# A change to a kernel

A Trainium2 kernel in Tile. Each change is traced through the code before it is run; then its result is given, and at the end why.

## The inputs

From the reference program:

~~~python
D_MODEL = 1024
BATCH = 1
SEQ = 512
DEPTH = 2
DEC_BATCH = 1
DEC_SEQ = 512
PAST_LEN = 128
RET_WIDTH = D_MODEL // 2
RET_HEADS = 4
RET_HEAD_DIM = RET_WIDTH // RET_HEADS
HY_WIDTH = D_MODEL // 4
POOL_WIDTH = D_MODEL // 4
POOL_GROUPS = 4
POOL_GROUP_DIM = POOL_WIDTH // POOL_GROUPS
POOL_WINDOWS = (2, 4, 8, 16)
IN_WIDTH = 4 * RET_WIDTH + 3 * HY_WIDTH + POOL_WIDTH
CHUNK = 128
ROPE_THETA = 10000.0
HY_ORDER = 2
HY_EMB_BANDS = 16
HY_EMB_DIM = 1 + 2 * HY_EMB_BANDS
HY_FILTER_HIDDEN = 64
HY_MIN_DECAY = math.log(1e-2) / 1.5
HY_MAX_DECAY = math.log(1e-2) / 0.3
D_FF = 2816
PLE_DIM = 256
EPS = 1e-6
kernel_name = "hybrid_retention_hyena_pool_encoder"
~~~

The reference program's inputs, by name, type and shape:

~~~text
x_prompt: float32 [1, 512, 1024]
x_sample: float32 [1, 512, 1024]
p_prompt: float32 [2, 1, 512, 256]
p_sample: float32 [2, 1, 512, 256]
norm_mix: float32 [2, 1024]
w_in: float32 [2, 1024, 3072]
ret_decay_fwd: float32 [2, 4]
ret_decay_bwd: float32 [2, 4]
ret_gn: float32 [2, 512]
hy_short_conv: float32 [2, 3, 768]
hy_w1: float32 [2, 33, 64]
hy_b1: float32 [2, 64]
hy_freq: float32 [2, 64]
hy_w2: float32 [2, 64, 64]
hy_b2: float32 [2, 64]
hy_w3: float32 [2, 64, 1024]
hy_bias: float32 [2, 2, 256]
pool_w: float32 [2, 4, 64, 64]
pool_scale: float32 [2, 256]
w_out: float32 [2, 1024, 1024]
norm_ffn: float32 [2, 1024]
ffn_w_up: float32 [2, 1024, 5632]
ffn_conv: float32 [2, 3, 2816]
ffn_w_down: float32 [2, 2816, 1024]
ple_w: float32 [2, 256, 1024]
ple_gate_w: float32 [2, 1024, 1024]
ple_norm: float32 [2, 1024]
norm_final: float32 [1024]
~~~

## The kernel

This version passes the check below. Parts that the changes do not touch are left out, as marked.

~~~python
from contextlib import ExitStack
import numpy as np
import concourse.bass as bass
import concourse.tile as tile
from concourse import mybir
from concourse._compat import with_exitstack
F32 = mybir.dt.float32
F16 = mybir.dt.float16
ACTF = mybir.ActivationFunctionType
ALU = mybir.AluOpType
PSUM = bass.MemoryType.PSUM
DRAM = bass.MemoryType.DRAM
T = 512
DM = 1024
NB = DM // 128
DEPTH = 2
HEADS = 4
DFF = 2816
NPAIR = DFF // 128
PARTS = [(0, 6), (6, 12), (12, 18), (18, 22)]
JOINT = 3
HYW = 256
EPS = 1e-6
WS = 64.0
QS = 8.0
PS = 8.0
VS = 4.0
MIXS = 16.0
FFS = 8.0
RS = 64.0
KS = 16384.0
LAG = 5
PLAIN = 3
LOOSE = {"fg": 2, "fu": 2, "o7": 1, "s7": 1, "q0": 1}
SOON = 100
GATED = 8
START = (5.0, 14.0, 3.0)
EARLY = "pl1"
FILTERS = (("r", 0), ("n", 0), ("i", 0), ("i", 1), ("r", 2), ("r", 3), ("i", 2), ("i", 3), ("r", 1))
LAT = {
    "cs": (0.9, 8.0),
    "h": (0.0, 8.0),
    "hb": (0.0, 13.0),
    "pool": (0.0, 15.0),
    "fold": (0.0, 7.0),
    "tok": (0.9, 4.0),
# ... lines 47 to 50 left out
    "ov": (2.6, 5.0),
    "mixr": (0.0, 7.5),
    "x": (0, 3.0),
    "act": (0, 2.5),
    "xs": (0.0, 1.5),
    "e": (0.0, 3.0),
    "xf": (0.0, 4.0),
    "xfb": (0.0, 9.0),
    "tot": (7.0, 8.0),
    "rec": (2.0, 0.0),
    "recip": (8.5, 4.0),
    "pace": (0.0, 2.0),
    "sin": (14.0, 17.0),
}
AHEAD = 21.0
WBUFS = 9
RBUFS = 4
V_NMIX, V_NFFN, V_PLE, V_GN, V_HYC, V_FC, V_PSC, V_LGF, V_LGB, V_END = 0, 8, 16, 24, 28, 46, 112, 114, 118, 122
def tile_order():
    names = ["v00", "v01", "v10", "v11"]
    for h, more in enumerate((["hy0", "hy1", "hy2", "hy3"], ["hy4", "hy5", "pl0"], ["pl1"], [])):
        names += [f"q{h}", f"k{h}", f"g{h}"] + more
    names += [f"o{m}" for m in range(NB)]
    for j in range(PLAIN):
        names += [f"fg{j}", f"fu{j}"]
    tiles, steps = list(names), list(names)
    for j in range(PLAIN, NPAIR):
        tiles += [f"fg{j}", f"fu{j}"]
        seven = [f"f{j}.{q}" for q in range(7)]
        if j == PLAIN:
            steps += seven
        else:
            last = steps.pop(cut)
            steps[cut:cut] = [seven[0], last, seven[1], seven[2]]
            steps += seven[3:]
        cut = len(steps) - 1
        for t, (a, b) in enumerate(PARTS):
            if j == b - 1 and t < JOINT:
                tiles += [f"e{x}{t}_{i}" for i in range(NB // 2) for x in "ab"]
                for i in range(NB // 2 + 1):
                    now, old = ([f"e{t}_{k}.{q}" for q in range(7)] for k in (i, i - 1))
                    if i == 0:
                        steps += now[:5]
                    elif i < NB // 2:
                        steps += [now[0], old[5], now[1], now[2], old[6], now[3], now[4]]
                    else:
                        steps += old[5:]
            elif j == b - 1:
                ds = [f"d{t}_{m}" for m in range(NB)]
                tiles += ds
                steps += ds
    more = ["p0", "p1"] + [f"s{m}" for m in range(NB)]
    return tiles + more, steps + more
def step_time(name):
    if name[0] == "e":
        a, b = PARTS[int(name[1])]
        return 0.3225 * (b - a)
    if "." in name:
        return 2.58
    if name[0] == "d":
        a, b = PARTS[int(name[1])]
        return 1.29 * (b - a)
    return 10.3
TILES, STEPS = tile_order()
TILE_AT = {n: i for i, n in enumerate(TILES)}
STEP_AT = {n: i for i, n in enumerate(STEPS)}
NT, NS = len(TILES), len(STEPS)
class Trunk:
    def __init__(self, ctx, tc, io, dbg=None, depth=DEPTH):
        self.tc, self.nc, self.io, self.dbg, self.depth = tc, tc.nc, io, dbg or {}, depth
        pool = lambda name, bufs, **k: ctx.enter_context(tc.tile_pool(name=name, bufs=bufs, **k))
        self.cp = pool("const", 1)
        self.wr = pool("wraw", RBUFS)
        self.wp = pool("wsplit", WBUFS)
        self.gp = pool("gen", 70)
        self.pp = pool("pad", 4)
        self.dp = pool("decay", 2)
        self.sp = pool("stat", 12)
        self.ps = pool("psum", 8, space=PSUM)
        self.dr = pool("dram", 1, space=DRAM)
        self.wt = {}
        self.plan_weights()
    def g(self, shape=(128, T), dt=F32, name="g"):
        return self.gp.tile(list(shape), dt, tag="g", name=name)
    def bank(self, shape=(128, T), dt=F32, name="ps"):
        return self.ps.tile(list(shape), dt, tag="ps", name=name)
    def act(self, out, in_, func=ACTF.Copy, **k):
        return self.nc.scalar.activation(out=out, in_=in_, func=func, **k)
    def stt(self, out, in0, scalar, in1, op0=ALU.mult, op1=ALU.add):
        return self.nc.vector.scalar_tensor_tensor(out=out, in0=in0, scalar=scalar, in1=in1, op0=op0, op1=op1)
    def tt(self, out, in0, in1, op, eng=None):
        return (eng or self.nc.vector).tensor_tensor(out=out, in0=in0, in1=in1, op=op)
    def ts(self, out, in0, s1, s2=None, op0=ALU.mult, op1=None, eng=None):
        k = {} if op1 is None else {"op1": op1}
        return (eng or self.nc.vector).tensor_scalar(out=out, in0=in0, scalar1=s1, scalar2=s2, op0=op0, **k)
    def load(self, out, in_):
        self.nc.sync.dma_start(out=out, in_=in_)
    def store(self, out, in_):
        self.nc.scalar.dma_start(out=out, in_=in_)
    def split(self, hi, lo, src, scale=1.0, eng=None):
        self.act(hi, src, scale=scale)
        if isinstance(scale, float) and scale == 1.0:
            self.tt(lo, src, hi, ALU.subtract, eng)
        else:
            self.stt(lo, src, scale, hi, ALU.mult, ALU.subtract)
    def dump(self, name, ap):
        if name in self.dbg:
            self.nc.sync.dma_start(out=self.dbg[name], in_=ap)
    def plan_weights(self):
        self.raws, self.pieces, self.need, self.at = [], [], [], []
        clock, wants = 0.0, []
        for i in range(self.depth * NS):
            l, name = divmod(i, NS)
            name = STEPS[name]
            j, _, q = name.partition(".")
            if not q:
# ... lines 167 to 169 left out
            else:
                if q == "0":
                    self.raws += [(l, r) for r in self.raw_names(j)]
                    self.pieces += [(self.piece_pair, l, j, k) for k in range(4)]
                wants.append((self.piece_pair, l, j, (0, 2, 2, 3, 3, 3, 3)[int(q)]))
            self.at.append(clock)
            clock += step_time(name)
        where = {p[1:]: k for k, p in enumerate(self.pieces)}
        for w in wants:
            self.need.append(max(self.need[-1:] + [where[w[1:]] + 1]))
        self.first = None
        self.wnext = self.lnext = self.freed = 0
        self.live, self.rawt = [], {}
    def room(self):
        here = min(self.pos)
        self.live = [u for u in self.live if u >= here]
        return len(self.live) < WBUFS
    def prep(self, i):
        while self.wnext < self.need[i]:
            assert self.room()
            self.piece()
        k = i
        while k + 1 < len(self.at):
            frm = min(self.pos) if "." in STEPS[(k + 1) % NS] else i
            if self.at[k + 1] > self.at[frm] + AHEAD:
                break
            k += 1
        while self.wnext < self.need[k] and self.room():
            self.piece()
    def piece(self):
        p = self.pieces[self.wnext]
        if self.first is not None and self.wnext < GATED:
            with self.tc.issue_after(self.first.ins):
                p[0](*p[1:])
        else:
            p[0](*p[1:])
        self.wnext += 1
        self.load_raws()
    def wtile(self, l, last):
        self.live.append(l * NS + STEP_AT[last])
        return self.wp.tile([128, 2, 1024], F16, tag="wspl", name="wspl")
    def width(self, name):
        if name[0] not in "de":
            return 1024
        a, b = PARTS[int(name[1 if name[0] == "d" else 2])]
        return (b - a) * 128
    def raw_names(self, j):
        return ("fg" + j[1:], "fu" + j[1:]) if j[0] == "f" else ("ea" + j[1:], "eb" + j[1:])
    def load_raws(self, ahead=RBUFS):
        while self.lnext < min(self.freed + ahead, len(self.raws)):
            l, name = self.raws[self.lnext]
            n = self.width(name)
            raw = self.wr.tile([128, 1024], F32, tag="wraw", name="wraw")
            self.load(raw[:, :n], self.io["w"][l * NT + TILE_AT[name]][:, :n])
            self.rawt[l, name] = raw
            self.lnext += 1
    def piece_tile(self, l, name):
        n = self.width(name)
        raw = self.rawt.pop((l, name))
        spl = self.wtile(l, name)
        if 2 <= self.wnext < GATED:
            self.act(raw[:, :n], raw[:, :n], scale=WS)
            self.split(spl[:, 0, :n], spl[:, 1, :n], raw[:, :n], 1.0, self.nc.gpsimd)
        else:
            self.split(spl[:, 0, :n], spl[:, 1, :n], raw[:, :n], WS)
        self.wt[l, name] = spl
        self.freed += 1
    def piece_pair(self, l, j, k):
        names, gq = self.raw_names(j), self.nc.gpsimd
        g, u = (self.rawt[l, n] for n in names)
        n = self.width(names[0]) // 2
        a11, a12, a21, a22 = g[:, 0:n], g[:, n:2 * n], u[:, 0:n], u[:, n:2 * n]
        if k == 2:
            self.tt(a22, a21, a22, ALU.add, gq)
            self.tt(a21, a11, a21, ALU.subtract, gq)
        elif k == 3:
            self.tt(a11, a22, a11, ALU.subtract, gq)
            self.tt(a12, a12, a11, ALU.subtract, gq)
        src, qs = ((g, (0, 2)), (a22, (6,)), (u, (5, 1)), (g, (3, 4)))[k]
        w, c = self.wtile(l, f"{j}.{(2, 6, 5, 4)[k]}"), len(qs) * n
        self.split(w[:, 0, 0:c], w[:, 1, 0:c], src[:, 0:c], WS)
        for i, q in enumerate(qs):
            self.wt[l, f"{j}.{q}"] = w[:, :, i * n:(i + 1) * n]
        if k == 3:
            self.freed += 2
            for n in names:
                del self.rawt[l, n]
    def weight(self, l, name, *ss):
        i = l * NS + STEP_AT[name]
        for s in ss:
            self.pos[s] = i
        self.prep(i)
        return self.wt[l, name]
    def mm3(self, out, w, xs, n=8, order=None):
        order = list(order or range(n))
        wv = w[:, :, 0:n * 128].rearrange("p l (k f) -> p l k f", k=n)
        for i, kb in enumerate(order):
            first, last = i == 0, i == len(order) - 1
            x = xs[kb]
            self.nc.tensor.matmul(out, wv[:, 0, kb, :], x[:, 0], start=first, stop=False)
            self.nc.tensor.matmul(out, wv[:, 0, kb, :], x[:, 1], start=False, stop=False)
            self.nc.tensor.matmul(out, wv[:, 1, kb, :], x[:, 0], start=False, stop=last)
    def pass3(self, out, lh, ll, rh, rl, first, last):
        self.nc.tensor.matmul(out, lh, rh, start=first, stop=False)
        self.nc.tensor.matmul(out, lh, rl, start=False, stop=False)
        self.nc.tensor.matmul(out, ll, rh, start=False, stop=last)
    def rsqrt(self, src, n, scale):
        st = lambda nm: self.sp.tile([128, 16], F32, tag="st", name=nm)[:, :n]
        t, y = st("t"), st("y")
        self.ts(t, src, scale, EPS, ALU.mult, ALU.add)
        self.tt(y, t, self.mhalf[:, :n], ALU.pow, self.nc.gpsimd)
        return y
    def sumsq(self, acc, x, scale=1.0, eng=None):
        sq = self.g(name="sq")
        self.act(sq, x, ACTF.Square, scale=scale)
        if acc is None:
            return sq
        new = self.g(name="acc")
        self.tt(new, acc, sq, ALU.add, eng)
        return new
    def load_first(self):
        nc, cp, io = self.nc, self.cp, self.io
        self.ident = cp.tile([128, 128], F32, name="ident")
        self.ident16 = cp.tile([128, 128], F16, name="ident16")
        self.ones = cp.tile([128, 128], F32, name="ones")
        nc.vector.memset(self.ones, 1.0)
        self.mhalf = cp.tile([128, 4], F32, name="mhalf")
        nc.vector.memset(self.mhalf, -0.5)
        self.load(self.ident, io["ident"])
        nc.vector.tensor_copy(self.ident16, self.ident)
        self.identr = cp.tile([128, 128], F16, name="identr")
        self.ts(self.identr, self.ident, 1.0 / RS)
        self.vec = [cp.tile([128, V_END], F32, name=f"vec{l}") for l in range(self.depth)]
        self.load(self.vec[0], io["vec"][0])
        self.rope = cp.tile([128, 2, T], F32, name="rope")
    def consts(self):
        nc, cp, io = self.nc, self.cp, self.io
        self.fcw, self.hcw, self.pscale, self.gns = [], [], [], []
        for l in range(1, self.depth):
            self.load(self.vec[l], io["vec"][l])
        for l in range(self.depth):
            v = self.vec[l]
            f = cp.tile([128, 108], F32, name=f"scaled{l}")
            self.ts(f[:, 0:18], v[:, V_HYC:V_HYC + 18], 1.0 / WS)
            self.ts(f[:, 18:84], v[:, V_FC:V_FC + 66], 1.0 / WS)
            self.ts(f[:, 84:86], v[:, V_PSC:V_PSC + 2], MIXS)
            self.ts(f[:, 86:90], v[:, V_GN:V_GN + 4], MIXS / (PS * VS))
            self.hcw.append(f[:, 0:18])
            self.fcw.append(f[:, 18:84])
            self.pscale.append(f[:, 84:86])
            self.gns.append(f[:, 86:90])
        self.nfin = cp.tile([128, NB], F32, name="nfin")
        self.load(self.nfin, io["nfin"])
        self.ddec = self.dr.tile([self.depth, HEADS, 128, 896], F32, name="ddec")
        self.ksp = self.dr.tile([9, 128, T], F32, name="ksp")
        self.xsp = self.dr.tile([2, NB, 128, T], F32, name="xsp")
    def log_sigmoid(self, out, x, n):
        st = lambda nm: self.sp.tile([128, 16], F32, tag="st", name=nm)[:, :n]
        ax, y, s, z, p = st("ax"), st("yy"), st("ss"), st("zz"), st("pp")
        self.ts(ax, x, -1.0)
        self.tt(ax, ax, x, ALU.min)
# ... lines 331 to 343 left out
    def decay_thread(self, l, ev):
        nc, io = self.nc, self.io
        dpm = [[self.g(name="dpm")[:, 0:448] for _ in range(2)] for _ in range(2)]
        for c in range(2):
            for k in range(2):
                self.load(dpm[c][k], io["dpm"][:, k, c * 448:(c + 1) * 448])
        lg = self.cp.tile([128, 8], F32, name=f"lg{l}")
        self.log_sigmoid(lg, self.vec[l][:, V_LGF:V_LGF + 8], 8)
        yield 0.0, 4.0
        for h in range(HEADS):
            for c in range(2):
                d = self.g(name="dect")[:, 0:448]
                self.ts(d, dpm[c][1], lg[:, 4 + h:5 + h])
                self.stt(d, dpm[c][0], lg[:, h:h + 1], d)
                self.act(d, d, ACTF.Exp)
                self.store(out=self.ddec[l, h][:, c * 448:(c + 1) * 448], in_=d)
# ... lines 360 to 375 left out
    def filter_thread(self, l, ev):
        nc, io = self.nc, self.io
# ... lines 378 to 408 left out
        S = [self.g([128, 2, HYW], name=f"fs{j}") for j in range(4)]
        D = [self.g([128, 2, HYW], name=f"fd{j}") for j in range(4)]
# ... lines 411 to 454 left out
        S = D = tot = X = dst = None
# ... lines 456 to 493 left out
    def take_filters(self, kh):
        self.kr = [kh["r", k] for k in range(4)]
        self.kd = [kh["i", k] for k in range(4)]
        self.kn = kh["n", 0]
    def conv3(self, p, w, j, n):
        c = self.g(name="conv")
        self.act(c, p, ACTF.Copy, scale=w[:, n + j:n + j + 1])
        self.stt(c[:, 1:T], p[:, 0:T - 1], w[:, j:j + 1], c[:, 1:T])
        self.stt(c[:, 0:T - 1], p[:, 1:T], w[:, 2 * n + j:2 * n + j + 1], c[:, 0:T - 1])
        return c
    def fold(self, c):
        ab = self.g([128, 2, 256], name="ab")
        self.tt(ab[:, 0], c[:, 0:256], c[:, 511:255:-1], ALU.add)
        self.tt(ab[:, 1], c[:, 0:256], c[:, 511:255:-1], ALU.subtract)
        s = self.g([128, 2, 2, 256], F16, name="abs")
        self.split(s[:, 0], s[:, 1], ab)
        return s
# ... lines 511 to 549 left out
    def inverse(self, y, cb):
# ... lines 551 to 563 left out
        out = self.g(name="yv")
        self.stt(out[:, 0:256], p[:, 0], 1.0 / 512, qs, ALU.mult, ALU.add)
        self.stt(out[:, 511:255:-1], p[:, 0], 1.0 / 512, qs, ALU.mult, ALU.subtract)
        return out
    def load_dft(self, l):
        if l > 0:
            kh = {}
            for i, key in enumerate(FILTERS):
                kh[key] = self.g(name="khat")
                self.load(kh[key], self.ksp[i])
            self.take_filters(kh)
        self.fwd, self.inv = [], []
        for i in range(4):
            f = self.g([128, 2, 2, 256], F16, name="fwd")
            self.load(f, self.io["dft_f"][i])
            self.fwd.append(f)
        for i in range(4):
            f = self.g([128, 2, 2, 256], F16, name="inv")
            self.load(f, self.io["dft_i"][i])
            self.inv.append(f)
    def pooling(self, p, b, rc):
        nc = self.nc
        gq = nc.gpsimd
        pad = lambda nm: self.pp.tile([128, 528], F32, tag="pad", name=nm)
        u = pad("pu")
        gq.memset(u[:, 0:8], 0.0)
        gq.memset(u[:, 520:528], 0.0)
        self.act(u[:, 8:520], p, scale=1.0 / WS)
        w2 = pad("pw2")
        self.tt(w2[:, 1:528], u[:, 0:527], u[:, 1:528], ALU.add, gq)
        w4 = pad("pw4")
        self.tt(w4[:, 2:527], w2[:, 1:526], w2[:, 3:528], ALU.add, gq)
        lo, hi = w2, w4
        if b == 1:
            w8 = pad("pw8")
            self.tt(w8[:, 4:525], w4[:, 2:523], w4[:, 6:527], ALU.add, gq)
            self.tt(w2[64:128, 8:520], w8[64:128, 4:516], w8[64:128, 12:524], ALU.add, gq)
            lo, hi = w8, w2
        m = self.g(name="pm")
        self.tt(m[0:64, :], lo[0:64, 8:520], rc[0:64, :], ALU.mult, gq)
        self.tt(m[64:128, :], hi[64:128, 8:520], rc[64:128, :], ALU.mult, gq)
        self.tt(m, m, u[:, 8:520], ALU.subtract, gq)
        return m
    def rotate(self, p):
        sw = self.g(name="sw")
        self.act(sw[0:64, :], p[64:128, :])
        self.act(sw[64:128, :], p[0:64, :])
        t = self.g(name="rt")
        self.tt(t, p, self.rope[:, 0], ALU.mult)
        self.tt(sw, sw, self.rope[:, 1], ALU.mult, self.nc.gpsimd)
        self.tt(t, t, sw, ALU.add, self.nc.gpsimd)
        r = self.g([128, 2, T], F16, name="qk")
        self.split(r[:, 0], r[:, 1], t)
        return r
    def values(self, l, hf, h, s, tp, out):
        wa, wb = self.weight(l, f"v{hf}0", s), self.weight(l, f"v{hf}1", s)
        wv = [w.rearrange("p l (k f) -> p l k f", k=4) for w in (wa, wb)]
        p = self.bank([128, 2, 256], name="vp")
        for i in range(2):
            tok = slice((tp * 2 + i) * 128, (tp * 2 + i + 1) * 128)
            for kb in range(8):
                w = wv[kb // 4]
                self.pass3(p[:, i], h[kb][:, 0, tok], h[kb][:, 1, tok], w[:, 0, kb % 4], w[:, 1, kb % 4], kb == 0, kb == 7)
        pv = p.rearrange("p i (h e) -> p (i h) e", h=2)
        mu = self.sp.tile([128, 16], F32, tag="st", name="mu")[:, 0:4]
        self.nc.vector.tensor_reduce(out=mu, in_=pv, axis=mybir.AxisListType.X, op=ALU.add)
        self.ts(mu, mu, -VS / (WS * 128))
        t = self.g([128, 4, 128], name="vc")
        self.stt(t, pv, VS / WS, mu.rearrange("p (a o) -> p a o", o=1).to_broadcast([128, 4, 128]), ALU.mult, ALU.add)
        v = self.g([128, 2, 4, 128], F16, name="v")
        self.split(v[:, 0], v[:, 1], t)
        out.append(v)
    def norm_steps(self, acc, scale, out):
        nc = self.nc
        with self.tc.high_priority(offset=SOON):
            cs = self.bank(name="cs")
            for b in range(4):
                nc.tensor.matmul(cs[:, b:b + 1], acc[:, b * 128:(b + 1) * 128], self.ones[:, 0:1], start=True, stop=True)
            r = self.rsqrt(cs[:, 0:4], 4, scale)
            rr = self.sp.tile([128, 2, 4], F16, tag="st", name="rr2")
            self.ts(rr[:, 0], r, RS)
            self.stt(rr[:, 1], r, RS, rr[:, 0], ALU.mult, ALU.subtract)
        yield LAT["cs"]
        rb = self.bank(name="rb")
        for b in range(4):
            for i in range(2):
# ... lines 650 to 653 left out
    def h_steps(self, s, x, acc, gain, h, keep=None):
# ... lines 655 to 657 left out
        with self.tc.high_priority(offset=SOON):
            for m in range(NB):
                t = self.g(name="hn")
                self.stt(t, x[m], gain[:, m:m + 1], out[0], ALU.mult, ALU.mult)
                hm = self.g([128, 2, T], F16, name="h")
                self.act(hm[:, 0], t)
                lo = self.tt(hm[:, 1], t, hm[:, 0], ALU.subtract, self.nc.gpsimd if m % 2 else None)
                if m == 7 and self.first is None:
                    self.first = lo
                h.append(hm)
                if keep is not None:
                    keep.append(t)
        yield LAT["h" if keep is None or s == 0 else "hb"]
        self.threads[s].urgent = False
    def pool_thread(self, l, b, m, u, pw, mix, ev):
        yield LAT["pool"]
        q = self.bank(name="pq")
        self.nc.tensor.matmul(q, pw, m, start=True, stop=True)
        out = self.g([128, 2, T], F16, name="mixp")
        self.split(out[:, 0], out[:, 1], q, self.pscale[l][:, b:b + 1])
        mix[6 + b] = out
        yield 0.86, 2.0
        ev.set()
    def hyena_thread(self, l, hy, evs, mix, ev):
        yield evs[0:2]
        ab = [self.fold(hy[cb]) for cb in range(2)]
# ... lines 684 to 710 left out
    def head_thread(self, l, hd, qk, v, sg, dec, mix, ev):
        yield LAT["qk"]
        pt = []
        for kb in range(4):
            p = self.bank(name="sc")
            kk = slice(kb * 128, (kb + 1) * 128)
            k, q = qk["k"], qk["q"]
            self.pass3(p, k[:, 0, kk], k[:, 1, kk], q[:, 0], q[:, 1], True, True)
            t = self.g(name="st")
            self.stt(t, p, PS / (QS * QS * 128.0 ** 0.5), dec[:, (3 - kb) * 128:(3 - kb) * 128 + T], ALU.mult, ALU.mult)
            s = self.g([128, 2, T], F16, name="pt")
            self.split(s[:, 0], s[:, 1], t)
            pt.append(s)
        yield LAT["pt"]
        p = self.bank(name="ov")
        for kb in range(4):
            vt = v[hd // 2][kb // 2]
            j = (kb % 2) * 2 + hd % 2
            self.pass3(p, vt[:, 0, j], vt[:, 1, j], pt[kb][:, 0], pt[kb][:, 1], kb == 0, kb == 3)
        sq = self.g(name="sq")
        self.act(sq, p, ACTF.Square, scale=1.0 / (PS * VS))
        t = self.g(name="rr")
        self.stt(t, p, self.gns[l][:, hd:hd + 1], sg, ALU.mult, ALU.mult)
        yield LAT["ov"]
        out = []
        yield from self.norm_steps(sq, 1.0 / 128, out)
        self.tt(t, t, out[0], ALU.mult)
        mx = self.g([128, 2, T], F16, name="mixr")
        self.split(mx[:, 0], mx[:, 1], t)
        mix[hd] = mx
        yield LAT["mixr"]
        ev.set()
    def main_thread(self, s):
        nc, io = self.nc, self.io
        me = self.threads[s]
        x = []
        acc = None
        for m in range(NB):
            t = self.g(name="x")
            nc.sync.dma_start(out=t, in_=io["x"][s, m])
            x.append(t)
        yield 0.0, 0.0
        for m in range(NB):
            acc = self.sumsq(acc, x[m])
        yield 0.0, 0.0
        for l in range(self.depth):
            vec = self.vec[l]
            h = []
            yield from self.h_steps(s, x, acc, vec[:, V_NMIX:V_NMIX + NB], h)
            x = None
            if s == 0 and l > 0:
                yield [self.ffn[l - 1].over]
            hw = self.hcw[l]
            mix = [None] * NB
            done = []
            hy, hev = [], [Event() for _ in range(6)]
            v = []
            for name in TILES[:TILE_AT["o0"]]:
                if name[0] == "v":
                    if name[2] == "0":
                        v.append([])
                        for tp in range(2):
                            self.values(l, int(name[1]), h, s, tp, v[-1])
                            yield 5.2, 0.0
                    continue
                if name == EARLY and s == 0 and l + 1 < self.depth:
                    self.spawn(self.filter_thread(l + 1, self.khat_ev[l + 1]))
                p = self._proj(l, name, h, s)
                if name[:2] == "hy":
                    if name == "hy0" and s == 0:
                        self.load_dft(l)
                    j = int(name[2])
                    hy.append(self.conv3(p, hw, j, 6))
                    yield 5.15, 0.0
                    hev[j].set(self.clock + 3.0)
                    if j == 0:
                        done.append(Event())
                        self.spawn(self.hyena_thread(l, hy, hev, mix, done[-1]))
                elif name[:2] == "pl":
                    b = int(name[2])
                    if b == 0:
                        pw = self.g(name="poolw")
                        self.load(pw[:, 0:256], io["poolw"][l])
                    rc = self.g(name="rc")
                    self.load(rc, io["rcnt"][b])
                    m = self.pooling(p, b, rc)
                    yield 5.15, 0.0
                    done.append(Event())
                    self.spawn(self.pool_thread(l, b, m, None, pw[:, b * 128:(b + 1) * 128], mix, done[-1]))
                elif name[0] == "q":
                    qk = {"q": self.rotate(p)}
                    yield 5.15, 0.0
                elif name[0] == "k":
                    qk["k"] = self.rotate(p)
                    yield 5.15, 0.0
                else:
                    hd = int(name[1])
                    sg = self.g(name="sg")
                    self.act(sg, p, ACTF.Sigmoid, scale=1.0 / WS)
                    self.stt(sg, p, 1.0 / WS, sg, ALU.mult, ALU.mult)
                    if hd == 0:
                        yield [self.decay_ev[l]]
                    dec = self.dp.tile([128, 896], F32, tag="dec", name="dec")
                    nc.sync.dma_start(out=dec, in_=self.ddec[l, hd])
                    yield 5.15, 0.0
                    done.append(Event())
                    self.spawn(self.head_thread(l, hd, qk, v, sg, dec, mix, done[-1]))
            h = None
            yield done
            src = io["x"] if l == 0 else self.xsp
            x = []
            acc = None
            for m in range(NB):
                t = self.g(name="x")
                self.load(t, src[s, m])
                p = self._proj(l, f"o{m}", mix, s)
                self.stt(t, p, 1.0 / (WS * MIXS), t)
                acc = self.sumsq(acc, t)
                x.append(t)
                me.urgent = m == 7
                yield 5.15, (0.0 if m < 7 else LAT["x"][1])
            mix = None
            h = []
            f = self.ffn[l]
            yield from self.h_steps(s, x, acc, vec[:, V_NFFN:V_NFFN + NB], h, f.hn[s])
            f.h[s], f.x[s] = h, x
            if s == 1:
                self.ffn_sums(f)
            for j in range(PLAIN):
                c = self.conv3(self._proj(l, f"fg{j}", h, s), self.fcw[l], j, NPAIR)
                self.act(c, c, ACTF.Gelu_apprx_tanh)
# ... lines 842 to 848 left out
            else:
                yield from self.ffn_joint(l, f)
                f.done.set(self.clock)
                yield 0.0, 0.0
            acts, t = f.acts[s], len(PARTS) - 1
            f.acts[s] = None
            pe = []
            for k in range(2):
                pin = self.g(name="pin")
                self.load(pin, io["p"][l, s, k])
                q = self.g([128, 2, T], F16, name="psp")
                self.split(q[:, 0], q[:, 1], pin)
                pe.append(q)
            for m in range(NB):
                self.down(l, t, m, s, acts, x)
                yield 0.645 * len(acts), 0.0
            acts = None
            xs = []
            for m in range(NB):
                t = self.g([128, 2, T], F16, name="xs")
                self.split(t[:, 0], t[:, 1], x[m])
                xs.append(t)
            yield LAT["xs"]
            e = []
            acc = None
            for m in range(NB):
                w = self.weight(l, f"p{m // 4}", s)[:, :, (m % 4) * 256:(m % 4 + 1) * 256]
                p = self.bank(name="pe")
                self.mm3(p, w, pe, n=2)
                t = self.g(name="e")
# ... lines 879 to 915 left out
    def gated(self, f, s, c, up):
        self.stt(c, up, FFS / WS, c, ALU.mult, ALU.mult)
        def part(t):
            at = self.g([128, 2, T], F16, name="at")
            self.split(at[:, 0], at[:, 1], t)
            return at
# ... lines 922 to 930 left out
        if (s, k) != (1, 0):
            right({(0, 0): 0, (0, 1): 2, (1, 1): 4}[s, k], c)
        if "t1" not in wide and (0, 0) in wide and (1, 0) in wide:
            wide["t1"] = wide[0, 0]
            self.tt(wide[0, 0], wide[1, 0], wide[0, 0], ALU.subtract)
            right(1, wide[0, 0])
        if "t2" not in wide and "t1" in wide and (1, 1) in wide:
            self.tt(wide[1, 0], wide[1, 1], wide[1, 0], ALU.subtract)
            right(5, wide[1, 0])
            wide["t2"] = wide[1, 1]
            self.tt(wide[1, 1], wide[1, 1], wide[0, 0], ALU.subtract)
            right(3, wide[1, 1])
        if "t2" in wide and (0, 1) in wide:
            self.tt(wide[0, 1], wide[0, 1], wide[1, 1], ALU.subtract)
            right(6, wide[0, 1])
            del f.wide[e]
    def ffn_sums(self, f):
        (a, b), gq = f.hn, self.nc.gpsimd
        f.sums = [[], [], [], []]
        def part(i, t):
            o = self.g([128, 2, T], F16, name="hs")
            self.split(o[:, 0], o[:, 1], t)
            f.sums[i].append(o)
        for k in range(4):
            self.tt(a[k], b[k], a[k], ALU.subtract, gq if k % 2 else None)
            part(0, a[k])
        for k in range(4):
            self.tt(b[k], b[k + 4], b[k], ALU.subtract, gq)
            self.tt(b[k + 4], b[k + 4], a[k], ALU.subtract)
            part(1, b[k + 4])
        for k in range(4):
            part(2, b[k])
        for k in range(4):
            self.tt(a[k + 4], a[k + 4], b[k + 4], ALU.subtract, gq)
            part(3, a[k + 4])
        f.hn = None
    def down(self, l, t, m, s, acts, x):
        p = self._proj(l, f"d{t}_{m}", acts, s, n=len(acts))
        self.stt(x[m], p, 1.0 / (WS * FFS), x[m])
    def ffn_joint(self, l, f):
        nc, fcw = self.nc, self.fcw[l]
        b11, b21, b22 = f.h[0][0:4], f.h[0][4:8], f.h[1][4:8]
        t1, t2, t3, t4 = f.sums
        f.h = f.sums = None
        right = (b11, t1, b21, t2, b22, t3, t4)
        state = {}
        first = STEP_AT[f"f{PLAIN}.0"]
        end = STEP_AT[f"d{len(PARTS) - 1}_0"]
        for name in STEPS[first:end]:
            j, q = name.split(".")
            q = int(q)
            w = self.weight(l, name, 0, 1)
            st = state.setdefault(j, {})
            if q in (0, 1, 2):
                st["XYZ"[q]] = self.bank(name=name[0] + "xyz"[q])
            p = st["XYZXYXX"[q]]
            if name[0] == "e":
                t, i = int(j[1]), int(j[3])
                xs = [f.right[q][e] for e in range(PARTS[t][0] // 2, PARTS[t][1] // 2)]
                self.product(p, w, xs, q < 3)
                s, m = ((0, 0), (1, 1), (0, 0), (1, 0), (1, 0), (1, 1), (0, 1))[q]
                x = f.x[s][2 * i + m]
                self.stt(x, p, 1.0 / (WS * FFS), x)
                if q in (2, 4):
                    del st["Z" if q == 2 else "Y"]
                if q == 6:
                    del state[j]
                if i == NB // 2 - 1:
                    for e in range(PARTS[t][0] // 2, PARTS[t][1] // 2):
                        del f.right[q][e]
                st = p = xs = x = None
                yield step_time(name), 0.0
                continue
            key, j = j, int(j[1:])
            self.product(p, w, right[q], q < 3)
            if q == 0:
                st["r1"] = self.g(name="r1")
                self.act(st["r1"], p)
            elif q == 1:
                st["r5"] = self.g(name="r5")
                self.act(st["r5"], p)
            elif q == 2:
                self.tt(st["r1"], p, st["r1"], ALU.add)
                st["c0"] = self.conv3(st.pop("r1"), fcw, j, NPAIR)
                self.act(st["c0"], st["c0"], ACTF.Gelu_apprx_tanh)
                del st["Z"]
            elif q == 3:
                st["r2"] = self.g(name="r2")
                self.act(st["r2"], p)
            elif q == 4:
                self.tt(st["r2"], p, st["r2"], ALU.add)
                st["c1"] = self.conv3(st.pop("r2"), fcw, j, NPAIR)
                self.act(st["c1"], st["c1"], ACTF.Gelu_apprx_tanh)
                del st["Y"]
            elif q == 5:
                self.tt(st["r5"], p, st["r5"], ALU.add)
                self.gated(f, 1, st.pop("c1"), st.pop("r5"))
            else:
                self.gated(f, 0, st.pop("c0"), p)
                del state[key]
            st = p = None
            yield 2.58, 0.0
    def product(self, out, w, xs, first):
        n = len(xs)
        for kb in range(n):
            wh, wl = (w[:, i, kb * 128:(kb + 1) * 128] for i in range(2))
            mm = lambda a, b, start=False, stop=False: self.nc.tensor.matmul(
                out, a, b, start=start, stop=stop, skip_group_check=not first)
            mm(wh, xs[kb][:, 0], start=first and kb == 0)
            mm(wh, xs[kb][:, 1])
            mm(wl, xs[kb][:, 0], stop=kb == n - 1)
    def ple_thread(self, e, acc, vec, ev):
        yield LAT["e"]
        out = []
        yield from self.norm_steps(acc, 1.0 / DM, out)
        for m in range(NB):
            self.stt(e[m], e[m], vec[:, V_PLE + m:V_PLE + m + 1], out[0], ALU.mult, ALU.mult)
        yield 0.0, 1.0
        ev.set()
    def spawn(self, gen):
        t = Thread(gen, len(self.threads))
        t.ready = self.clock
        self.threads.append(t)
        return t
    def schedule(self, mains):
        for t in mains:
            t.main = True
        while True:
# ... lines 1059 to 1062 left out
            for t in live:
                if t.wait is not None:
# ... lines 1065 to 1067 left out
                    t.wait = None
                lag = LAG + LOOSE.get(STEPS[self.pos[0] % NS][:2], 0)
                if t is mains[0] and not mains[1].over and self.pos[0] - self.pos[1] >= lag:
                    continue
                able.append(t)
            now = [t for t in able if t.ready <= self.clock + 0.05]
            if not now:
                first = min(t.ready for t in able)
                now = [t for t in able if t.ready <= first + 0.05]
            now.sort(key=lambda t: (t.main and not t.urgent, t.at))
            t = now[0]
            self.clock = max(self.clock, t.ready)
            t.step(self)
    def _proj(self, l, nm, h, s, n=8):
        p = self.bank(name=nm)
        self.mm3(p, self.weight(l, nm, s), h, n=n)
        return p
    def run(self):
        self.threads = []
        self.clock = 0.0
        self.pos = [0, 0]
        self.decay_ev = [Event() for _ in range(self.depth)]
        self.khat_ev = [Event() for _ in range(self.depth)]
        self.ffn = [Ffn() for _ in range(self.depth)]
        a = self.spawn(self.main_thread(0))
        b = self.spawn(self.main_thread(1))
        self.load_first()
        a.step(self)
        a.step(self)
        self.load_raws(2)
        f = self.spawn(self.filter_thread(0, self.khat_ev[0]))
        f.step(self)
        b.step(self)
        self.load_raws()
        self.load(self.rope, self.io["rope"])
        self.consts()
        self.piece()
        self.piece()
        for _ in range(3):
            a.step(self)
        b.step(self)
        self.clock = 0.0
        a.ready, b.ready, f.ready = START
        b.urgent = True
        for l in range(self.depth):
            self.spawn(self.decay_thread(l, self.decay_ev[l])).ready = 25.0 + 400.0 * l
        self.schedule([a, b])
class Ffn:
    def __init__(self):
        self.h, self.x, self.hn, self.sums = [None, None], [None, None], [[], []], None
        self.acts, self.done = [[], []], Event()
        self.count, self.wide, self.right = [0, 0], {}, [{} for _ in range(7)]
        self.over = Event()
class Event:
    def __init__(self):
        self.time = None
        self.owner = None
    def set(self, time=None):
        self.time = Thread.now if time is None else time
class Thread:
    now = 0.0
    def __init__(self, gen, at):
        self.gen, self.at, self.ready, self.wait, self.over, self.main = gen, at, 0.0, None, False, False
        self.urgent = False
    def step(self, k):
        Thread.now = max(self.ready, k.clock)
        try:
            r = next(self.gen)
        except StopIteration:
            self.over = True
            return
        if isinstance(r, list):
            self.wait = list(r)
        else:
            k.clock += r[0]
            self.ready = k.clock + r[1]
@with_exitstack
def trunk_kernel(ctx: ExitStack, tc: tile.TileContext, io, dbg=None, depth=DEPTH):
    k = Trunk(ctx, tc, io, dbg, depth)
    with tc.manual_schedule(engines={mybir.EngineType.PE, mybir.EngineType.SP}):
        k.run()
def _parts(a):
    hi = a.astype(np.float16)
    lo = (a - hi.astype(np.float64)).astype(np.float16)
    return hi, lo
def tables():
# ... lines 1154 to 1158 left out
    ang = (np.arange(T, dtype=f4)[:, None] * inv[None, :]).astype(np.float64)
    cos, sin = np.cos(ang).T * (QS / WS), np.sin(ang).T * (QS / WS)
    out["rope"] = np.stack([np.concatenate([cos, cos]), np.concatenate([-sin, sin])], 1).astype(f4)
    delta = np.arange(896)[None, :] - 384 - np.arange(128)[:, None]
    out["dpm"] = np.stack([np.maximum(delta, 0), np.maximum(-delta, 0)], 1).astype(f4)
# ... lines 1164 to 1223 left out
    def put(l, name, m):
        k = m.shape[0] // 128
        v = m.reshape(k, 128, m.shape[1]).transpose(1, 0, 2).reshape(128, -1)
        w[l, TILE_AT[name], :, :v.shape[1]] = v
# ... lines 1228 to 1283 left out
def kernel(**inputs):
# ... lines 1285 to 1287 left out
    arrays, io = {}, {}
    for name, v in pack(inputs).items():
        arrays[f"in_{name}"] = v
        io[name] = nc.dram_tensor(f"in_{name}", v.shape, mybir.dt.from_np(v.dtype), kind="ExternalInput").ap()
    io["y"] = nc.dram_tensor("out_y", (2, NB, 128, T), F32, kind="ExternalOutput").ap()
# ... lines 1293 to 1298 left out
~~~

## The check

Each version is built for the chip and then run in the instruction-level simulator with its race detector on. The run must end, and the outputs must be finite and agree with the reference within bounds. A version can fail by a data race, a semaphore race, a deadlock, NaN or inf, wrong values, a read of memory that it has not written, or a refusal by the build. The simulator fills memory that was never written with NaN and refuses most reads of bytes that still belong to an earlier tile. Tile gives a tile its slot at its first write; tiles of one tag take their slots in the order in which the code first writes them, while other ready work may be reordered; a deadlock over slots is found when the kernel is built. The race detector takes semaphore waits and drains, with what follows from them, as order. Queue order serves between TensorE's matmuls and transposes, except in the row-tile case below; on another engine it does not order a compute instruction's write after an earlier compute instruction's read, whatever the distance. It also counts as data races, when nothing orders them, two engines on one PSUM bank and 32-partition quadrant, reads included; two matmuls from different row tiles of one tiling mode into one bank and quadrant; and two Pool instructions in which different Q7 cores both read or both write the same 16 partitions, the cores being counted from each operand's start partition. A wait on an engine's compute instruction covers its earlier compute instructions. Most reads of SBUF or PSUM bytes last written under another tensor's name are refused, padding included.

## Change 1, to the kernel above

~~~diff
--- before.py
+++ after.py
@@ -66,6 +66,12 @@
 WBUFS = 9
 RBUFS = 4
 V_NMIX, V_NFFN, V_PLE, V_GN, V_HYC, V_FC, V_PSC, V_LGF, V_LGB, V_END = 0, 8, 16, 24, 28, 46, 112, 114, 118, 122
+def lace(pairs):
+    out = []
+    for a, b in zip(pairs, pairs[1:] + [None]):
+        out += [f"{a}.{q}" for q in ((0, 1, 2) if a == pairs[0] else ())] + [f"{a}.3", f"{a}.4"]
+        out += [f"{b}.0", f"{a}.5", f"{b}.1", f"{b}.2", f"{a}.6"] if b else [f"{a}.5", f"{a}.6"]
+    return out
 def tile_order():
     names = ["v00", "v01", "v10", "v11"]
     for h, more in enumerate((["hy0", "hy1", "hy2", "hy3"], ["hy4", "hy5", "pl0"], ["pl1"], [])):
@@ -74,31 +80,20 @@
     for j in range(PLAIN):
         names += [f"fg{j}", f"fu{j}"]
     tiles, steps = list(names), list(names)
+    pairs = []
     for j in range(PLAIN, NPAIR):
         tiles += [f"fg{j}", f"fu{j}"]
-        seven = [f"f{j}.{q}" for q in range(7)]
-        if j == PLAIN:
-            steps += seven
-        else:
-            last = steps.pop(cut)
-            steps[cut:cut] = [seven[0], last, seven[1], seven[2]]
-            steps += seven[3:]
-        cut = len(steps) - 1
+        pairs.append(f"f{j}")
         for t, (a, b) in enumerate(PARTS):
-            if j == b - 1 and t < JOINT:
-                tiles += [f"e{x}{t}_{i}" for i in range(NB // 2) for x in "ab"]
-                for i in range(NB // 2 + 1):
-                    now, old = ([f"e{t}_{k}.{q}" for q in range(7)] for k in (i, i - 1))
-                    if i == 0:
-                        steps += now[:5]
-                    elif i < NB // 2:
-                        steps += [now[0], old[5], now[1], now[2], old[6], now[3], now[4]]
-                    else:
-                        steps += old[5:]
-            elif j == b - 1:
-                ds = [f"d{t}_{m}" for m in range(NB)]
-                tiles += ds
-                steps += ds
+            if j == b and t < JOINT:
+                down = [f"e{t}_{i}" for i in range(NB // 2)]
+                tiles += [f"e{x}{d[1:]}" for d in down for x in "ab"]
+                pairs += down if t < JOINT - 1 else down[:-1]
+    pairs.append(f"e{JOINT - 1}_{NB // 2 - 1}")
+    steps += lace(pairs)
+    last = [f"d{len(PARTS) - 1}_{m}" for m in range(NB)]
+    tiles += last
+    steps += last
     more = ["p0", "p1"] + [f"s{m}" for m in range(NB)]
     return tiles + more, steps + more
 def step_time(name):
@@ -235,7 +230,7 @@
         self.wt[l, name] = spl
         self.freed += 1
     def piece_pair(self, l, j, k):
-        names, gq = self.raw_names(j), self.nc.gpsimd
+        names, gq = self.raw_names(j), None if j == f"f{PLAIN}" else self.nc.gpsimd
         g, u = (self.rawt[l, n] for n in names)
         n = self.width(names[0]) // 2
         a11, a12, a21, a22 = g[:, 0:n], g[:, n:2 * n], u[:, 0:n], u[:, n:2 * n]
@@ -983,14 +978,20 @@
             st = state.setdefault(j, {})
             if q in (0, 1, 2):
                 st["XYZ"[q]] = self.bank(name=name[0] + "xyz"[q])
+            last = name == STEPS[end - 1]
+            if last:
+                st["X"] = self.bank(name="ew")
             p = st["XYZXYXX"[q]]
             if name[0] == "e":
                 t, i = int(j[1]), int(j[3])
                 xs = [f.right[q][e] for e in range(PARTS[t][0] // 2, PARTS[t][1] // 2)]
-                self.product(p, w, xs, q < 3)
+                self.product(p, w, xs, q < 3 or last)
                 s, m = ((0, 0), (1, 1), (0, 0), (1, 0), (1, 0), (1, 1), (0, 1))[q]
                 x = f.x[s][2 * i + m]
                 self.stt(x, p, 1.0 / (WS * FFS), x)
+                if q == 5 and STEPS[end - 1] == f"{j}.6":
+                    x = f.x[0][2 * i + 1]
+                    self.stt(x, p, 1.0 / (WS * FFS), x)
                 if q in (2, 4):
                     del st["Z" if q == 2 else "Y"]
                 if q == 6:
~~~

### Trace

1. Hunks in order.
 - `lace` is new: it interleaves step names of consecutive pairs.
 - `tile_order`: the `e` groups move one pair later, `e2_3` moves behind `f21`, and the `d3_m` names follow. TILES order, STEPS order, `plan_weights` and the lifetime of every `g` slot follow from it.
 - `piece_pair`: for `f3` the combinations run on the vector engine, on the `wraw` tiles.
 - `ffn_joint`: the last step takes a fresh bank `ew`. The last `q == 5` also adds its bank to `f.x[0][7]`, and the last product uses `start`.

2. Names. `pairs` = f3, f4, f5, f6, e0_0..e0_3, f7..f12, e1_0..e1_3, f13..f18, e2_0, e2_1, e2_2, f19, f20, f21, e2_3. With `d = "e0_0"`, `f"e{x}{d[1:]}"` gives `ea0_0`, which `raw_names` asks for. `e2_3` is included in `down` for `tiles`, so it is packed. The number of tiles is unchanged, and `put` uses `TILE_AT`. Closed.

3. `lace` by hand. First: f3.0 f3.1 f3.2 f3.3 f3.4 f4.0 f3.5 f4.1 f4.2 f3.6. Middle: f6.3 f6.4 e0_0.0 f6.5 e0_0.1 e0_0.2 f6.6. Last: e2_3.3 e2_3.4 e2_3.5 e2_3.6, then d3_0. Every pair has 0..6 in ascending order, and `first`/`end` span them all.

4. Are the `e0` operands written in time? `e0_0.0` reads `f.right[0][0..2]`, and the `e0_0` operands together need f0..f5. f5.6 stands before f6.3, so `gated` for f5 is issued earlier. The same holds for f11 and f17. Closed.

5. Weight tiles. At b.1 the live ones are a's pieces 1 (until a.6), plus b's 0, 1 and 2, with prefetch bounded by `room()` at `WBUFS = 9`. The a.5 piece has passed. The `assert self.room()` has spare slots. Raw tiles are taken and freed in the order of the `.0` steps. `need` takes a running maximum. Closed.

6. PSUM. At b.2 the held banks are a's X and b's X, Y, Z; `Y` of a went at a.4. That is four of 8. The `ew` bank comes when X, after its reads at q 5, is no longer named. Closed.

7. Last-step arithmetic. Formerly x[0][7] received X holding products 0, 3, 5 and 6. Now X(0,3,5) is added at q 5, and `ew` holds product 6 alone, with `start=first and kb == 0` true. The sum is the same. The bits of the fresh bank are cleared by that start, as the Trainium skill's PSUM page says of `first_mm`. Closed.

8. `gq = None` makes `tt` use `self.nc.vector`, a legal SBUF add and subtract. Tile orders these against the loads and `split`. Closed.

9. The `g` pool has 70 slots. How many tiles are live through the joint phase? `right = (b11, t1, b21, t2, b22, t3, t4)` is seven lists of 4: 28 tiles, all read again by every `f` pair until f21. `f.x` holds 8 per sequence: 16. Together 44. Each finished wide index `e` adds 7 tiles in `f.right`, 3 indices per part: 21. At the end of a part this is 65, counting each tile only up to its last access.

10. First boundary. f6.1 and f6.2 hold r5 and c0 (67), f6.3 adds r2 (68), and f6.4 runs `conv3(st.pop("r2"))`, whose new tile is written from r2 while r2 is live (69). It falls to 68, then f6.5 leaves c0 and c1 (67). f6.6 leaves two wide tiles and `right` 0 and 1: 69. e0_3 then deletes each `right[q]`: by e0_3.4, 15 are free before f7.0. So 69 of 70 fits; part 1 repeats it with f12.

11. Last boundary. After f17 there are 65 again. f18 belongs to part (18, 22), whose results go to `f.acts` for `down`. The body of `gated` is partly left out, but `self.down(..., acts, x)` with `n=len(acts)` and four blocks in each `d3` tile needs one split tile per pair and sequence. After f18.6: 65 + 2 = 67. e2_0, e2_1 and e2_2 have `i` 0 to 2, so they release nothing, and e2_3 still reads all 21 `right` tiles.

12. f19 with 67 held: f19.0 r1, 68. f19.1 r5, 69. f19.2 conv output beside r1, 70, then 69. f19.3 r2, 70. f19.4 needs the conv output c1 while r2 is its input: 71. Could any of the 67 be freed meanwhile? The 28 operands are read by f20 and f21. The 21 are read by e2_3, the 2 acts and 16 x tiles by `down`. r5 and c0 wait for the gating at f19.5 and f19.6, and c0 has no bank to meet before f19.6. r5 is needed with c1, which is the blocked tile.

13. Can the tensor queue run past this point and free slots? Its order is fixed by `manual_schedule`. f20.0 can fill its X. The read `self.act(st["r1"], p)` makes a new `g` tile, which comes after c1 in the tag's order and so is blocked. f20.3 accumulates into that same X and must follow that read. So the queue stops at or before f20.3, while the first release of operands (b11) needs f21.0, and of `right` needs e2_3.0, both later. That is a cycle.

14. Does a slip of one slot in the count rescue it? f20 begins with 4 acts, 69 held. By f20.4 it needs r5, c0, r2 and c1, 73, still before f21.0. So the excess is three, not one. In the earlier order e2_3.6 stood before f18.3, so the last part started from 44 and never came near 70.

15. Weighing. Names, weights, banks and arithmetic of the final split step all close. The certain fault on every schedule is the `g` pool: holding the 21 `right` tiles of part 2 across f19 and f20, with acts accumulating, asks for 71 to 73 of 70 slots, and the releases stand behind the blocked writes. The forecast is a slot deadlock found when the kernel is built. The remaining doubt lies in the unprinted lines of `gated`.

Verdict before the run: it deadlocks (chance of passing: 11 in 100).

### Result

The version deadlocked.

~~~text
DeadlockException: Deadlock detected!
Tile conv_8966 (needed by I-8967, InstActivation from kernel.py::133) is waiting for a slot of tag 'g' of pool 'gen' (bufs=70); all of that tag's slots are held by at_7423, at_7427, at_7887, at_7891, at_7895, at_7954, at_7958, at_8089, at_8093, at_8168, at_8172, at_8176, at_8235, at_8239, at_8370, at_8374, at_8449, at_8453, at_8457, at_8516, at_8520, at_8591, at_8641, conv_8912, h_4893, h_4898, h_4903, h_4908, h_4913, h_4918, h_4923, h_4928, h_5200, h_5205, h_5210, h_5215, hs_5323, hs_5327, hs_5331, hs_5335, hs_5340, hs_5345, hs_5350, hs_5355, hs_5358, hs_5361, hs_5364, hs_5367, hs_5371, hs_53 [cut]
Tile wraw_9184 (needed by I-9185, InstDMACopy from kernel.py::142) is waiting for a slot of tag 'wraw' (without tag= or offset=, a tile's tag is its name) of pool 'wraw' (bufs=4); all of that tag's slots are held by wraw_8922, wraw_8924, wraw_9050, wraw_9052.
Tile wspl_9125 (needed by I-9126, InstActivation from kernel.py::133) is waiting for a slot of tag 'wspl' (without tag= or offset=, a tile's tag is its name) of pool 'wsplit' (bufs=9); all of that tag's slots are held by wspl_8865, wspl_8870, wspl_8919, wspl_8950, wspl_8986, wspl_8991, wspl_9047, wspl_9084, wspl_9120.
If the tiles on a line above must be live at the same time, raise bufs= for their tag or give some of them another tag.
  line 1294, in kernel: with tile.TileContext(nc, schedule_with_timeline_sim=True) as tc:
~~~

## Trying a fix

Step 12 found this fault: conv_8966 is c1 of f19.4, conv_8912 is c0, and at_8591 with at_8641 are f18's acts beside 21 `right` tiles, in the pool of 70. The list is cut after hs_5367, hs_5371. `e2_3` must release before f19's products.

~~~diff
--- before.py
+++ after.py
@@ -89,6 +89,5 @@
                 down = [f"e{t}_{i}" for i in range(NB // 2)]
                 tiles += [f"e{x}{d[1:]}" for d in down for x in "ab"]
-                pairs += down if t < JOINT - 1 else down[:-1]
-    pairs.append(f"e{JOINT - 1}_{NB // 2 - 1}")
+                pairs += down
     steps += lace(pairs)
     last = [f"d{len(PARTS) - 1}_{m}" for m in range(NB)]
@@ -979,5 +978,5 @@
             if q in (0, 1, 2):
                 st["XYZ"[q]] = self.bank(name=name[0] + "xyz"[q])
-            last = name == STEPS[end - 1]
+            last = name == f"e{JOINT - 1}_{NB // 2 - 1}.6"
             if last:
                 st["X"] = self.bank(name="ew")
@@ -990,5 +989,5 @@
                 x = f.x[s][2 * i + m]
                 self.stt(x, p, 1.0 / (WS * FFS), x)
-                if q == 5 and STEPS[end - 1] == f"{j}.6":
+                if q == 5 and j == f"e{JOINT - 1}_{NB // 2 - 1}":
                     x = f.x[0][2 * i + 1]
                     self.stt(x, p, 1.0 / (WS * FFS), x)
~~~

With e2_3 between e2_2 and f19, e2_3.0 to e2_3.4 free 15 slots before f19.0 and the rest follow; f19 to f21 run from about 46 to 52 held. The f18 peak, 69 of 70, was already passed. Both `ew` tests follow e2_3: with the first left at `STEPS[end - 1]`, f21.6 would lose its X sum. `ew` beside f19's X, Y, Z makes four banks of 8. Remaining risks are never-reached code after f19 and side threads in layer 1. Chance of passing: 85 in 100.

The patched version passed the check.

The run confirms the order with `e2_3` before f19 in both layers; the patched version was not run on a chip. It cures the fault. "`e2_3` must release before f19's products" is too strict: f19.0 to f19.2 stand before e2_3.6, which frees three tiles. The estimate "from about 46 to 52 held" is also loose: f19.0 adds `r1` to 52 held tiles, which makes 53, and f21 falls below 46 as its products free the 28 operands. Given up are `e2_3`'s products between f21.6 and d3_0. `ew` stays with `e2_3`; no run tested its hunks alone.

## Why change 1 failed

The deciding rule: one tag's tiles are first written in code order, as the check says, and a slot frees only after its tile's last use. Before the change, e2_3.6 stood ahead of f18.3, so part 2's `right` tiles were gone before the first acts of part 3 were made, and the 70 slots of `gen` were enough.

On a chip. The build stops while the instructions are being ordered, so no program exists and nothing reaches a chip.

The trace in hindsight. The forecast was right, and step 12 decided it: 67, 69, 70, then 71 at f19.4. Step 13 correctly shows why the queue cannot pass f20.3. Step 14 is false in "So the excess is three, not one": f20.4's `c1` would be a 73rd tile, but f21.0's matmuls follow f20.4 on the tensor queue without needing it, and they free the four `b11` tiles. The excess is two at most, and the "71 to 73" of step 15 carries the same error. Its "f20 begins with 4 acts, 69 held" is false too: `lace` puts f20.0 before f19.5, so only f18's two acts exist there, beside f19's `r5`, `c0` and `c1`. Step 14 is also false in "the last part started from 44 and never came near 70": in the earlier order f18.0 to f18.2 stood before e2_0.0, so f18.2's conv output beside `r1` and `r5` made 65 + 3 = 68, and only from f18.3 on was the base 44. Steps 9 to 11 leaned on the partly unprinted `gated`; the `at` names in the message bear out seven tiles per finished wide index and one act per sequence and pair. The patched version keeps 70 slots and passes.

To carry over. When steps are reordered so that a group which frees operands comes after the next part has begun, count the pool's live tiles step by step. At each tile over the limit, ask whether the in-order tensor queue can still reach the matmul that frees a slot.
